# A change to a kernel

A Trainium2 kernel in raw Bass. Each change is traced through the code before it is run; then its result is given, and at the end why.

## The inputs

From the reference program:

~~~python
D_MODEL = 1024
BATCH = 1
SEQ = 512
DEPTH = 2
CHUNK = 64
Q_BLOCK = 128
N_MIXERS = 2
ATTN_HEADS = 8
ATTN_HEAD_DIM = 64
ATTN_WIDTH = ATTN_HEADS * 2 * ATTN_HEAD_DIM
ROPE_DIM = ATTN_HEAD_DIM // 4
ROPE_THETA = 500000.0
CONV_WIDTH = 3
CONV_CH = D_MODEL
D_FF = -(-8 * D_MODEL // (3 * 256)) * 256
ALPHA = (2 * DEPTH) ** 0.25
BETA = (8 * DEPTH) ** -0.25
N_ATTN_LAYERS = (DEPTH + 1) // 2
N_CONV_LAYERS = DEPTH // 2
LN_EPS = 1e-5
NEG_INF = -1e30
DEPTH_2 = 1
N_HEADS_ATTN = 8
N_KV_HEADS = 2
HEAD_DIM_ATTN = 64
ATTN_GROUP = N_HEADS_ATTN // N_KV_HEADS
WINDOW = 128
ATTN_BLOCK = WINDOW
N_REL_BUCKETS = 32
REL_MAX_DISTANCE = 128
N_HEADS_MLSTM = 4
HEAD_DIM_MLSTM = 128
MLSTM_CHUNK = 64
CONV_WIDTH_2 = 5
ATTN_Q_W = N_HEADS_ATTN * HEAD_DIM_ATTN
ATTN_KV_W = N_KV_HEADS * HEAD_DIM_ATTN
MLSTM_W = N_HEADS_MLSTM * HEAD_DIM_MLSTM
MLSTM_GATE_W = 2 * 2 * N_HEADS_MLSTM
MERGE_W = 2 * D_MODEL
D_IN_PROJ = sum(IN_SPLITS)
N_GROUPS = 4
EXPERTS_PER_GROUP = 8
TOP_K_EXPERT = 2
def setup_inputs(seed=0):
    out = dict(first_inputs(seed))
    for name, value in second_inputs(seed + 1).items():
        if name != "x":
            out[name + "_2"] = value
    return out
def setup_inputs(seed=0):
    import zlib
    import numpy as np
    out = dict(_drawn_inputs(seed))
    spreads = {}
    factors = {'attn_lambda_q2': 5.712,
     'attn_subln_g': 2.909,
     'norm1_g_2': 3.376,
     'attn_q_gain_2': 6.664,
     'attn_k_gain_2': 7.375,
     'attn_sink_2': 8.0,
     'mlstm_conv_b_2': 18.733,
     'mlstm_out_gain_2': 4.933,
     'merge_b_2': 7.072,
     'norm2_g_2': 2.704,
     'b_router_group_2': 3.343,
     'b_router_expert_2': 3.149}
    for name, (base, spread) in spreads.items():
        noise = np.random.default_rng([zlib.crc32(name.encode()), seed]).standard_normal(out[name].shape)
        drawn = base * np.exp(spread * noise) if base else spread * noise
        out[name] = __import__('jax').numpy.asarray(drawn.astype(out[name].dtype))
    for name, factor in factors.items():
        out[name] = (out[name] * factor).astype(out[name].dtype)
    return out
~~~

## The kernel

This version passes the check below. Parts that the changes do not touch are left out, as marked.

~~~python
import math
from contextlib import ExitStack, contextmanager
import numpy as np
import concourse.bass as bass
from concourse import mybir
F32 = mybir.dt.float32
F32R = mybir.dt.float32r
I32 = mybir.dt.int32
U32 = mybir.dt.uint32
ALU = mybir.AluOpType
ACT = mybir.ActivationFunctionType
AX_X = mybir.AxisListType.X
P = 128
SEQ = 512
TILES = SEQ // P
D = 1024
DC = D // P
BANKF = 512
HEADS = 8
# ... lines 20 to 26 left out
LN_EPS = 1e-5
# ... lines 28 to 56 left out
RING = 4
U1 = TILES * HEADS
# ... lines 59 to 72 left out
class Count:
    def __init__(self, sem):
        self.sem, self.start, self.n, self.first = sem, 0, 0, 0
    def add(self, k=1):
        self.n += k
        return self.now
    @property
    def now(self):
        return self.start + self.n
    def mod(self, m):
        return (self.first + self.n) % m
# ... lines 84 to 103 left out
def build(nc, A, out):
    ctx = ExitStack()
    with ctx:
# ... lines 107 to 113 left out
        def sem(name):
            return ctx.enter_context(nc.semaphore(name))
# ... lines 116 to 118 left out
        xhi = place("xhi", [P, DC, SEQ], F32R)
        xlo = place("xlo", [P, DC, SEQ], F32R)
# ... lines 121 to 126 left out
        ident = place("ident", [P, P], F32)
# ... lines 128 to 131 left out
        nmax = place("nmax", [P, 2, 2], F32)
        lsum = place("lsum", [P, 2, 2], F32)
# ... lines 134 to 137 left out
        vtok = place("vtok", [P, TILES, D], F32, aa)
        qk = place("qk", [P, 2, TILES, BANKF], F32, aa)
        prob = place("prob", [P, 2, 2, SEQ], F32, aa)
# ... lines 141 to 147 left out
        oss = place("oss", [P, U1], F32, aa)
        orstd = place("orstd", [P, U1], F32, aa)
        rl = place("rl", [P, U1, 2], F32, aa)
        ratio = place("ratio", [P, 2], F32, aa)
        gsub = place("gsub", [P, 2], F32, aa)
# ... lines 153 to 160 left out
        wo_hi = [place(f"wo_hi{i}", [P, 2, BANKF], F32R, [wo_at[i]])[:, :, :] for i in range(RING)]
        wo_lo = [place(f"wo_lo{i}", [P, 2, BANKF], F32R, [wo_at[i] + 4096])[:, :, :] for i in range(RING)]
# ... lines 163 to 251 left out
        before = gb[:, 1, 384:512]
# ... lines 253 to 255 left out
        g3 = place("g3", [P, D], F32, [af[0]])
        assert af[0] + 4096 <= nc.sbuf_usable_end and max(ad[0], at2[0], am[0]) <= nc.sbuf_usable_end
        assert max(aa[0], af[0], ac[0]) <= nc.sbuf_usable_end, (aa[0], af[0], nc.sbuf_usable_end)
        relrows = nc.dram_tensor("relrows", [HEADS, P * NREL], F32, kind="Internal").ap()
        y2d = nc.dram_tensor("y2d", [TOP * SEQ, D], F32, kind="Internal").ap()
        x2d = nc.dram_tensor("x2d", [SEQ, D], F32, kind="Internal").ap()
        ps = ctx.enter_context(nc.psum_tensor("ps", [P, 8, BANKF], F32))
# ... lines 263 to 265 left out
        w_used = sem("w_used")
        acc_free = sem("acc_free")
        tile_full = sem("tile_full")
# ... lines 269 to 281 left out
        rope_done = sem("rope_done")
        qk_turned = sem("qk_turned")
        s_full = sem("s_full")
        max_ready = sem("max_ready")
        exp_done = sem("exp_done")
        a_ready = sem("a_ready")
        a_turned = sem("a_turned")
        at_ready = sem("at_ready")
        o_full = sem("o_full")
        o_kept = sem("o_kept")
        o_sq = sem("o_sq")
# ... lines 293 to 298 stand in the diff
        side_ready = sem("side_ready")
        k_hi = sem("k_hi")
        k_lo = sem("k_lo")
        cw_in = sem("cw_in")
        rel_in = sem("rel_in")
        pool_step = sem("pool_step")
# ... lines 305 to 384 left out
        scr4 = scr[:, :, :].rearrange("p a (b n) -> p (a b) n", n=BANKF)
        def sc2(k, w):
            return scr[:, 0, (k % 2) * 512:(k % 2) * 512 + w]
        def pT2(k, w):
            return scr[:, 1, (k % 2) * 512:(k % 2) * 512 + w]
        cut = gb[:, 1, 0:2 * P].rearrange("p (d t) -> p d t", d=2)
        sw = [scr4, sw1[:, :, :]]
        relkept = qkT[:, HEADS:2 * HEADS, :]
# ... lines 393 to 398 stand in the diff
            pair = [0]
            loads = [Count(w_loaded[s]) for s in range(RING)]
            hi, lo = Count(w_hi), Count(w_lo)
            def slot_free(j, since=None):
                if since is None and j < RING:
                    return
                sp.wait_ge(w_hi, j - RING + 1)
                sp.wait_ge(w_lo, j - RING + 1)
            def load(parts):
                j = pair[0]
                slot_free(j)
                for dst, src in parts(j % RING):
                    sp.dma_start(dst, src).then_inc(w_loaded[j % RING], 16)
                pair[0] += 1
            def moe_loads(sp):
                wx = A["l_expert"]
                sp.wait_ge(w_used, pair[0])
# ... lines 416 to 429 left out
                for t in range(TILES):
                    for k in range(TOP):
                        sp.dma_start(wexp[2 * t + k][:, 0:D], y2d[k * SEQ + t * P:k * SEQ + (t + 1) * P, :]).then_inc(y_in[t], 16)
# ... lines 433 to 436 left out
            def rows_stream(w, chunks, tail, halves):
                steps = [(k, half) for k in range(0, chunks - tail, 2) for half in range(2)]
                steps += [(k, half) for half in halves for k in range(chunks - tail, chunks, 2)]
# ... lines 440 to 445 left out
            def looped(n, parts):
                j0 = pair[0]
                with sp.Fori(0, n) as g:
                    for u in range(RING):
# ... lines 450 to 452 left out
                        for dst, src in parts(g, u, s):
                            sp.dma_start(dst, src).then_inc(w_loaded[s], 16)
# ... lines 455 to 494 left out
        def _(act):
            loads = [Count(w_loaded[s]) for s in range(RING)]
            hi, step = Count(w_hi), Count(act_step)
            used = Count(w_used)
            xthi = Count(xt_hi)
            sd = Count(sd_ready)
            def split(cols=BANKF, dmas=1, behind=RING, dst=None):
                s = hi.mod(RING)
                act.wait_ge(w_loaded[s], loads[s].add(16 * dmas))
                if dst is None and hi.first + hi.n >= RING:
                    act.wait_ge(w_used, hi.now - (behind - 1))
                act.copy(whi[:, s, :, 0:cols] if dst is None else dst, wraw[:, s, :, 0:cols]).then_inc(w_hi, 1)
                hi.add()
            def xt_split(t):
                for b in range(2):
                    act.wait_ge(xt_full, xthi.now + 1)
                    act.copy(xhi[:, 4 * b:4 * b + 4, t * P:(t + 1) * P],
                             ps[:, 2 * t + b, :].rearrange("p (c n) -> p c n", c=4)).then_inc(xt_hi, 1)
                    xthi.add()
            def roots(t, kinds):
                for kind in kinds:
                    act.wait_ge(ms_ready, sd.now + 1)
                    act.activation(rstd[:, t:t + 1], mv[:, t, 1:2], ACT.Sqrt, bias=epsc[:, kind:kind + 1],
                                   scale=1.0 if kind == 0 else 1.0 / D).then_inc(sd_ready, 1)
                    sd.add()
            def norm_tail(next_split, kinds=(0,), order=(0, 1, 2, 3), split_tile=xt_split):
                roots(order[0], kinds)
                roots(order[1], kinds)
                split_tile(order[0])
                split_tile(order[1])
                roots(order[2], kinds)
                for _ in range(RING):
                    next_split()
                split_tile(order[2])
                roots(order[3], kinds)
                split_tile(order[3])
            act.dma_start(ident[:, :], A["c_ident"]).then_inc(const_in, 16)
# ... lines 532 to 536 left out
            act.dma_start(gsub[:, 0:1], A["attn_subln_g"][0].rearrange("(e a) -> e a", a=1)).then_inc(const_in, 16)
            act.dma_start(gb[:, 0, :], A["ln1_g"][0].partition_broadcast(P)).then_inc(gb_in, 16)
            act.dma_start(gb[:, 1, :], A["ln1_b"][0].partition_broadcast(P)).then_inc(gb_in, 16)
            act.dma_start(rows[0:BUCKETS + 1, 0, 0:HEADS], A["l_rel_table"]).then_inc(rel_in, 16)
            act.dma_start(rows[0:BUCKETS + 1, 1, :], A["c_buckets"]).then_inc(rel_in, 16)
            for _ in range(RING):
                split()
            for t in range(TILES):
                xt_split(t)
            act.wait_ge(rel_kept, 2)
            act.dma_start(relrows.rearrange("h (q c) -> q h c", c=NREL), relkept).then_inc(rel_stored, 16)
            for g in range(1, 6):
                for _ in range(4):
# ... lines 550 to 571 stand in the diff
                    act.wait_ge(a_turned, u + 1)
                    if u >= 2:
                        act.wait_ge(o_full, u - 1)
                    act.copy(attnT[:, u % 2, 0:nk], ps[:, 4 + u % 2, 0:nk]).then_inc(at_ready, 1)
                if k >= 4:
                    u = k - 4
                    b, h = divmod(u, HEADS)
                    act.wait_ge(o_kept, u + 1)
                    if u:
# ... lines 581 to 595 stand in the diff
            free.add(6)
            def next_norm(g, b):
                act.dma_start(gb[:, 0, :], g.partition_broadcast(P)).then_inc(gb_in, 16)
                if b is not None:
                    act.dma_start(gb[:, 1, :], b.partition_broadcast(P)).then_inc(gb_in, 16)
            def product_groups(n, dmas, cols, take, keep, next_split):
                per = {c: RING for c in (hi, used)} | {c: 1 for c in (free, kh, side)}
                per |= {c: 16 * dmas for c in loads}
                def body(g, following):
                    for _ in range(RING):
                        following()
                    act.wait_ge(w_used, used.add(RING))
                    act.wait_ge(acc_free, free.now)
                    par = free.mod(2)
                    take(par).then_inc(side_ready, 1)
                    side.add()
                    act.wait_ge(acc_free, free.add())
                    keep(g).then_inc(k_hi, 1)
                    kh.add()
                groups(act, n - 1, per, lambda g: body(g, lambda: split(cols=cols, dmas=dmas)))
                body(n - 1, next_split)
            def ffn(next_split, kinds=(0,)):
                product_groups(
                    FC // 2, 2, BANKF,
                    lambda par: act.activation(scr[:, 0, :], ps[:, 4 * par:4 * par + 2, :].rearrange("p b n -> p (b n)"), ACT.Silu),
                    lambda g: act.copy(hhi[:, bass.ds(g * 2, 2), :].rearrange("p c n -> p (c n)"), scr[:, 1, :]),
                    lambda: split())
                first = hi.now - RING
                for _ in range(FC - 3 * RING):
                    split()
                for i in range(RING):
                    act.wait_ge(w_used, first + 2 * (i + 1))
                    split(dst=down_hi[i])
                for _ in range(RING):
                    split(behind=2 * RING)
                used.add(FC)
                norm_tail(next_split, kinds)
            norm_tail(lambda: split(dmas=2, behind=2 * RING))
            next_norm(A["ln2_g"][0], A["ln2_b"][0])
            ffn(lambda: split(cols=3 * P, dmas=3, behind=2 * RING))
# ... lines 636 to 655 left out
            def root2(cols):
                act.wait_ge(n2_ms, n2s.now + 1)
                act.activation(ds2[:, 0:cols], ds2[:, 0:cols], ACT.Sqrt).then_inc(n2_sd, 1)
# ... lines 659 to 667 left out
            for d in range(2):
                f = slice(64 * d + 32, 64 * d + 36)
                act.wait_ge(gate_arg, d + 1)
                act.activation(rows[f, 1, :], rows[f, 1, :], ACT.Exp).then_inc(gate_exp, 1)
            for d in range(2):
                f = slice(64 * d + 32, 64 * d + 36)
                act.wait_ge(gate_exp, d + 1)
                act.activation(rows[f, 2, :], rows[f, 1, :], ACT.Ln, bias=1.0).then_inc(gate_ln, 1)
# ... lines 676 to 679 left out
            def side_kept(g):
                act.wait_ge(w_used, first + 4 * (g + 1))
# ... lines 682 to 688 left out
            def keep_probs(j):
# ... lines 690 to 694 left out
                act.copy(pT2(j, w), ps[:, 2, 0:w]).then_inc(c2_keptT, 1)
            for k in range(U1 + 2):
# ... lines 697 to 700 left out
                if k < U1:
# ... lines 702 to 706 left out
                    act.activation(sc2(k, w), sc2(k, w), ACT.Exp, bias=nmax[:, 0, k % 2:k % 2 + 1],
                                   accum_out=lsum[:, 0, k % 2:k % 2 + 1]).then_inc(c2_exp, 1)
                    act.activation(lsum[:, 1, k % 2:k % 2 + 1], vecs[:, V_SINK + h:V_SINK + h + 1], ACT.Exp,
                                   bias=nmax[:, 0, k % 2:k % 2 + 1]).then_inc(c2_exp, 1)
# ... lines 711 to 714 left out
                if 10 <= k < 14:
                    for n in range(2 * (k - 10), 2 * (k - 10) + 2):
                        act.wait_ge(conv_done, n + 1)
                        act.activation(qkm[:, n, :], qkm[:, n, :], ACT.Silu, bias=vecs[:, V_CONVB + n:V_CONVB + n + 1]).then_inc(conv_silu, 1)
                if k >= 2 and k % HEADS == 1:
                    n = (k - 2) // HEADS
                    act.wait_ge(c2_out, k - 1)
                    act.copy(q2T[:, :, n * P:(n + 1) * P], ps[:, 3, :].rearrange("p (c n) -> p c n", n=P)).then_inc(ya_kept, 1)
            used.add(4 * len(PARTS))
            act.wait_ge(cols_kept, 2)
            act.activation(enm[:, :, :], enm[:, :, :], ACT.Exp).then_inc(enm_ready, 1)
            def weigh(u):
                h, d = divmod(u, 2)
                act.wait_ge(diag_ready, u + 1)
                for si in range(TILES):
# ... lines 730 to 732 left out
                    if t1 > t0:
                        act.activation(wt[:, si, t0:t1], ps[:, 4 + u % 2, t0:t1], ACT.Exp,
                                       bias=acol[:, si, 64 * d + h:64 * d + h + 1]).then_inc(wt_part, 1)
                    dia = slice(si * P, (si + 1) * P)
                    act.activation(wt[:, si, dia], diag[:, u % 2, dia], ACT.Exp,
                                   bias=acol[:, si, 64 * d + h:64 * d + h + 1]).then_inc(wt_ready, 1)
# ... lines 739 to 762 left out
            act.activation(ds2[:, 16:32], ds2[:, 16:32], ACT.Sqrt, bias=epsc[:, 1:2], scale=1.0 / P).then_inc(hm_sd, 1)
            for h in range(MH):
                act.wait_ge(hm_turned, h + 1)
                act.activation(xhi[:, 4 + h, :], ps[:, 4 + h, :], ACT.Identity, scale=vecs[:, V_OG + h:V_OG + h + 1]).then_inc(ym_hi, 1)
            for half in range(2):
# ... lines 768 to 770 left out
                act.copy(uhi[:, 4 * half:4 * half + 4, :], mgs[:, 4 * half:4 * half + 4, :]).then_inc(u_hi, 1)
# ... lines 772 to 782 left out
            act.activation(earg[:, :, :], earg[:, :, :], ACT.Exp).then_inc(e_exp, 1)
            act.wait_ge(routed, 1)
            more = act.value_load(be[0:1, UNITS:UNITS + 1], min_val=EXPERTS // 2 - 1, max_val=PAIRS - 1)
            def keep_tokens(n):
                act.wait_ge(xg_turned, n + 1)
                act.copy(mx[:, :, :].rearrange("p (b c) n -> p b (c n)", b=2), ps[:, 4:6, :]).then_inc(mx_ready, 1)
# ... lines 789 to 800 left out
        def _(pool):
            lo = Count(w_lo)
            def split(cols=BANKF, dst=None):
                s = lo.mod(RING)
                pool.wait_ge(w_hi, lo.now + 1)
                h, l = dst or (whi[:, s, :, 0:cols], wlo[:, s, :, 0:cols])
                pool.tensor_tensor(l, wraw[:, s, :, 0:cols], h.bitcast(F32), ALU.subtract).then_inc(w_lo, 1)
                lo.add()
            def extra_splits(his, los):
                for dst in zip(his, los):
                    split(dst=dst)
            def splits(n, cols=BANKF):
                with turns(pool, n // RING, {lo: RING}):
                    for _ in range(RING):
                        split(cols)
# ... lines 816 to 822 stand in the diff
            splits(DC * 4, 3 * P)
            extra_splits(cout_hi, cout_lo)
            splits(RING)
            splits(FC // 2 * 4 + FC - 2 * RING)
            extra_splits(down_hi, down_lo)
            splits(RING)
# ... lines 829 to 837 left out
            pool.tensor_tensor(gwlo[:, :, :, 0:4], g4, gwhi[:, :, :, 0:4].bitcast(F32), ALU.subtract).then_inc(gw_split, 1)
            splits(4, 2 * KVW)
            splits(4 * 8)
            pool.wait_ge(w_used, lo.now)
            pool.wait_ge(ya_kept, TILES)
            for u in range(2 * MH):
                if u < 4:
                    pool.tensor_copy(xhi[:, u, :], q2T[:, u, :]).then_inc(ya_hi, 1)
                    pool.wait_ge(ya_hi, u + 1)
                    pool.tensor_tensor(xlo[:, u, :], q2T[:, u, :], xhi[:, u, :].bitcast(F32), ALU.subtract).then_inc(ya_lo, 1)
                else:
                    split()
# ... lines 850 to 854 left out
            pool.tensor_tensor(rwlo[:, :, :], rwraw[:, :, :], rwhi[:, :, :].bitcast(F32), ALU.subtract).then_inc(rw_split, 1)
            pool.wait_ge(w_lo, lo.now)
            pool.wait_ge(w_used, lo.now)
# ... lines 858 to 868 left out
            def column(m, n):
                if steps.n or not isinstance(n, int):
                    pool.wait_ge(idx_now, steps.now)
                pool.tensor_copy(nowi[:, m, 0:1], idx[:, m, bass.ds(n, 1)]).then_inc(idx_now, 1)
                pool.wait_ge(idx_now, steps.add())
                pool.tensor_tensor(mark[:, :], ident[:, 0:1], ident[:, 0:1], ALU.mult).then_inc(idx_now, 1)
# ... lines 875 to 894 left out
        def _(dve):
            step = Count(dve_step)
            used, free, tfull = Count(w_used), Count(acc_free), Count(tile_full)
            ms, xn, xtlo = Count(ms_ready), Count(xn_ready), Count(xt_lo)
            gbs = Count(gb_in)
            def run(ins, count=step):
                ins.then_inc(count.sem, 1)
                dve.wait_ge(count.sem, count.add())
            relk = Count(rel_kept)
            def xt_low(t):
                for b in range(2):
                    dve.wait_ge(xt_hi, xtlo.now + 1)
                    hiv, lov = (x[:, 4 * b:4 * b + 4, t * P:(t + 1) * P] for x in (xhi, xlo))
# ... lines 908 to 913 left out
            def ln_rest(t, last=None):
# ... lines 915 to 920 left out
                dve.wait_ge(sd_ready, ms.now)
# ... lines 922 to 925 left out
            def norm_stage(chunks, half, rest, tail=2 * RING, order=(0, 1, 2, 3)):
                end = used.add(chunks)
                for n, t in enumerate(order[:3]):
                    dve.wait_ge(tile_full, tfull.add())
# ... lines 930 to 932 left out
                    if n:
                        xt_low(order[n - 1])
                t = order[3]
                dve.wait_ge(w_used, end - tail // 2)
                half(t, 0)
                xt_low(order[2])
                dve.wait_ge(w_used, end)
# ... lines 940 to 943 left out
            run(dve.memset(epsc[:, 0:1], LN_EPS))
# ... lines 945 to 952 left out
            def rope(g):
                v = qk[:, g % 2, :, :]
                dve.wait_ge(w_used, used.add(DC // 2))
# ... lines 956 to 962 left out
                run(dve.tensor_tensor(x1, r[:, 0, :, :], r[:, 1, :, :], ALU.subtract))
                run(dve.tensor_tensor(x2, r[:, 2, :, :], r[:, 3, :, :], ALU.add), ropes)
            ropes = Count(rope_done)
            def keep_turned(g):
                dve.wait_ge(qk_turned, g + 1)
                run(dve.tensor_scalar(qkT[:, 4 * g:4 * g + 4, :], ps[:, 4 * (g % 2):4 * (g % 2) + 4, :],
                                      DH ** -0.5 if g < 2 else 1.0, None, ALU.mult), free)
            rope(0)
            for g in range(1, 4):
                if g == 3:
                    dve.wait_ge(rel_stored, 16)
# ... lines 974 to 983 stand in the diff
            run(dve.tensor_reduce(lams[:, 0:2], lamv[:, 0::2, :], AX_X, ALU.add), lp)
            dve.wait_ge(lam_exp, 1)
            run(dve.tensor_tensor(lams[:, 4:5], lams[:, 3:4], lams[:, 2:3], ALU.subtract))
            run(dve.tensor_scalar(lams[:, 5:6], lams[:, 4:5], LAM_INIT, None, ALU.subtract))
            run(dve.tensor_scalar(gsub[:, 1:2], gsub[:, 0:1], 1.0 - LAM_INIT, None, ALU.mult))
            mx, ar, ok = Count(max_ready), Count(a_ready), Count(o_kept)
            oms, onr, olr = Count(oms_ready), Count(on_ready), Count(ol_ready)
            def peak(u):
                nk = (u // HEADS + 1) * P
                bk = 2 * (u % 2)
                dve.wait_ge(s_full, u + 1)
                run(dve.memset(ps[0:CHUNK, bk:bk + 2, nk - CHUNK:nk], NEG))
                run(dve.tensor_reduce(nmax[:, u % 2, :], ps[:, bk:bk + 2, 0:nk], AX_X, ALU.max, negate=True), mx)
            def mix(u):
                nk = (u // HEADS + 1) * P
                q = u % 2
                dve.wait_ge(exp_done, 2 * u + 2)
                run(dve.reciprocal(rl[:, u, :], lsum[:, q, :]))
                run(dve.scalar_tensor_tensor(ratio[:, q:q + 1], lsum[:, q, 0:1], lams[:, 5:6], rl[:, u, 1:2], ALU.mult, ALU.mult))
                if u >= 2:
                    dve.wait_ge(a_turned, u - 1)
                run(dve.scalar_tensor_tensor(attn[:, q, 0:nk], prob[:, q, 1, 0:nk], ratio[:, q:q + 1],
                                             prob[:, q, 0, 0:nk], ALU.mult, ALU.add), ar)
            def keep_o(u):
                b, h = divmod(u, HEADS)
                dve.wait_ge(o_full, u + 1)
                run(dve.tensor_scalar(otok[:, b, h * P:(h + 1) * P], ps[:, 6 + u % 2, 0:P], rl[:, u, 0:1], None, ALU.mult), ok)
            peak(0)
            for k in range(U1 + 3):
                if 1 <= k <= U1:
# ... lines 1014 to 1042 stand in the diff
                def body(g):
                    par = free.mod(2)
                    dve.wait_ge(w_used, used.add(RING))
                    dve.wait_ge(side_ready, side.add())
                    run(make(g, par), free)
                    dve.wait_ge(k_hi, kh.add())
                    run(low(g), kl)
                groups(dve, n, {used: RING, side: 1, kh: 1, free: 1, kl: 1} | per_step, body)
            per_step = {}
            def ffn(rest=ln_rest):
                product_groups(
# ... lines 1054 to 1056 left out
                    lambda g: dve.tensor_tensor(hlo[:, bass.ds(g * 2, 2), :].rearrange("p c n -> p (c n)"), scr[:, 1, :],
                                                hhi[:, bass.ds(g * 2, 2), :].rearrange("p c n -> p (c n)").bitcast(F32),
                                                ALU.subtract))
# ... lines 1060 to 1073 left out
            product_groups(
                DC, gated,
                lambda g: dve.tensor_tensor(ylo[:, bass.ds(g, 1), :].rearrange("p c n -> p (c n)"), scr[:, 1, 0:SEQ],
                                            yhi[:, bass.ds(g, 1), :].rearrange("p c n -> p (c n)").bitcast(F32), ALU.subtract))
            gb_due[0] = 32
            norm_stage(DC, ln_half, ln_rest, order=CONV_ORDER)
            per_step = {}
            def rms_scale(t, gain):
                h, x = hres[:, t, :], scr[:, t % 2, :]
                dve.wait_ge(sd_ready, ms.now)
                run(dve.reciprocal(rstd[:, t:t + 1], rstd[:, t:t + 1]))
# ... lines 1085 to 1098 left out
            def head_norm(v, s, n, cols):
# ... lines 1100 to 1102 left out
                dve.wait_ge(n2_sd, n2m.now)
                run(dve.reciprocal(ds2[:, 0:n], ds2[:, 0:n]))
                return ds2[:, 0:n].unsqueeze(2).to_broadcast([P, n, DH2])
            dve.wait_ge(w_used, used.add(4))
# ... lines 1107 to 1111 left out
            dve.wait_ge(w_used, used.add(4))
# ... lines 1113 to 1158 left out
            dve.wait_ge(w_used, used.add(4))
# ... lines 1160 to 1163 left out
            dve.wait_ge(relb_in, 16 * HEADS)
            for k in range(U1):
# ... lines 1166 to 1170 left out
                if ENDED.get(k) == KM:
                    dve.wait_ge(w_used, first + 4)
                    for b in range(MH):
                        run(dve.tensor_copy(cpad[1][:, b, PADT:PADT + SEQ], ps[:, 4 + b, :]), bf)
                if ENDED.get(k) == VM:
                    dve.wait_ge(w_used, first + 8)
# ... lines 1177 to 1257 left out
            for half in range(2):
                ga_, gm_ = mgs[:, 4 * half:4 * half + 4, :], mgs[:, 8 + 4 * half:12 + 4 * half, :]
                for g in (ga_, gm_):
                    par = free.mod(2)
                    dve.wait_ge(w_used, used.add(2))
# ... lines 1263 to 1334 left out
            mine = rs[:, 3:6:2, 0, :]
# ... lines 1336 to 1392 left out
            for t in range(TILES):
                dve.wait_ge(y_in[t], 32)
                for k in range(TOP):
                    run(dve.scalar_tensor_tensor(hres[:, t, :], wexp[2 * t + k][:, 0:D],
                                                 wk[:, k, t:t + 1], hres[:, t, :], ALU.mult, ALU.add), xn if k else step)
        @block.tensor
        def _(pe):
            pair = Count(w_used)
            xt = Count(xt_full)
            free, klo, xlow, xnr = Count(acc_free), Count(k_lo), Count(xt_lo), Count(xn_ready)
            def pair_ready(ahead=0):
                pe.wait_ge(w_lo, pair.now + 1 + ahead)
            def three(dst, ahi, alo, bhi, blo, start, stop):
                pe.matmul(dst, ahi, bhi, start=start, stop=False)
                pe.matmul(dst, ahi, blo, start=False, stop=False)
                return pe.matmul(dst, alo, bhi, start=False, stop=stop)
            def turn(t, src):
                for c in range(DC):
                    mm = pe.transpose(ps[:, 2 * t + c // 4, (c % 4) * P:(c % 4 + 1) * P], src[:, c * P:(c + 1) * P], ident[:, :])
                    if c % 4 == 3:
                        mm.then_inc(xt_full, 1)
                        xt.add()
            def turn_normed(t, source=None):
                src = source(t) if source else hres[:, t, :]
                for b in range(2):
                    pe.wait_ge(xn_ready, xnr.add())
                    for c in range(4 * b, 4 * b + 4):
# ... lines 1420 to 1426 stand in the diff
                    if u == 2:
                        pe.wait_ge(xt_lo, xlow.now)
                    s = pair.mod(RING)
                    for c in range(2):
                        k = 2 * u + c
                        for t in range(TILES):
                            tok = slice(t * P, (t + 1) * P)
                            mm = three(ps[:, 4 * par + t, 0:cols], xhi[:, k, tok], xlo[:, k, tok],
# ... lines 1435 to 1440 stand in the diff
                    pe.wait_ge(acc_free, free.now - 1)
                for u in range(chunks // 2):
                    pair_ready()
                    if u == 2:
                        pe.wait_ge(xt_lo, xlow.now)
                    s = pair.mod(RING)
                    for c in range(2):
                        k = 2 * u + c
                        for b in range(banks):
                            f = slice(b * P, (b + 1) * P)
                            mm = three(ps[:, 4 * par + b, :], whi[:, s, c, f], wlo[:, s, c, f],
                                       xhi[:, first + k, :], xlo[:, first + k, :], k == 0, k == chunks - 1)
                    mm.then_inc(w_used, 1)
                    pair.add()
                    if between and u == 0:
                        between()
                free.add()
            def ffn(source=None, middle=RING):
                groups(pe, FC // 2, {pair: RING, free: 1}, lambda g: feature_group(4))
                base = klo.now
# ... lines 1461 to 1467 stand in the diff
                        tok = slice(t * P, (t + 1) * P)
                        mm = three(ps[:, 2 * t + half, :], ahi[:, k0 + c, tok], alo[:, k0 + c, tok],
                                   bhi[:, c, :], blo[:, c, :], k0 + c == 0, k0 + c == chunks - 1)
                    return mm
                ring = lambda n: (whi[:, (pair.mod(RING) + n) % RING, :, :], wlo[:, (pair.mod(RING) + n) % RING, :, :])
                pe.wait_ge(acc_free, free.now - 1)
                late = (free.first + free.n - 1) % 2
                if chunks > tail:
                    for tiles in ((2 - 2 * late, 3 - 2 * late), (2 * late, 2 * late + 1)):
                        for n in range(2):
                            pair_ready(n)
                            if tiles[0] == 2 * late:
                                pe.wait_ge(acc_free, free.now)
                            for t in tiles:
                                ready(0, t)
                                mm = products(t, n, 0, *ring(n))
                            if tiles[0] == 2 * late:
                                mm.then_inc(w_used, 1)
                    pair.add(2)
                    for k0 in range(2, chunks - tail, 2):
                        for half in range(2):
                            pair_ready()
                            ready(k0, 0)
                            for t in range(TILES):
                                mm = products(t, half, k0, *ring(0))
                            mm.then_inc(w_used, 1)
                            pair.add()
                ks = range(chunks - tail, chunks, 2)
                steps = [(half, k0) for half in halves for k0 in ks]
                kept = list(extra) + [ring(len(extra) + n) for n in range(RING)] if halves[0] == 1 else [ring(n) for n in range(RING)] + list(extra)
                steps = [(n, half, k0, kept[n]) for n, (half, k0) in enumerate(steps)]
                for p, t in enumerate(order):
                    pe.wait_ge(acc_free, free.now - (1 if chunks <= tail and t // 2 != late else 0))
                    mine = steps if p < 3 else sorted(steps, key=lambda a: (a[1], a[0]))
                    for m, (n, half, k0, (bhi, blo)) in enumerate(mine):
                        if p == 0:
                            pair_ready(n)
                        ready(k0, t)
                        mm = products(t, half, k0, bhi, blo)
                        if p == 3:
# ... lines 1508 to 1515 stand in the diff
                turn_normed(order[3], source)
                pe.wait_ge(xt_lo, xlow.add(2 * TILES) - 1)
            pe.wait_ge(rel_in, 32)
            for h in range(HEADS):
                mm = pe.matmul(ps[:, h, :], rows[0:BUCKETS + 1, 0, h:h + 1].to_broadcast([BUCKETS + 1, P]),
                               rows[0:BUCKETS + 1, 1, :], start=True, stop=True)
                if h % 4 == 3:
                    mm.then_inc(rel_full, 1)
            pe.wait_ge(rel_kept, 2)
            pe.wait_ge(const_in, 16 * 8)
            pe.wait_ge(x_in, 16)
# ... lines 1527 to 1546 stand in the diff
                if u >= 2:
                    pe.wait_ge(exp_done, 2 * (u - 1))
                for c in range(2):
                    part = slice(c * DH, (c + 1) * DH)
# ... lines 1551 to 1556 stand in the diff
                    pe.wait_ge(at_ready, u - 1)
                for j in range(u // HEADS + 1):
                    mm = pe.transpose(ps[:, 4 + u % 2, j * P:(j + 1) * P], attn[:, u % 2, j * P:(j + 1) * P], ident[:, :])
                mm.then_inc(a_turned, 1)
            def values(u):
                b, h = divmod(u, HEADS)
                pe.wait_ge(at_ready, u + 1)
                if u >= 2:
                    pe.wait_ge(o_kept, u - 1)
                for j in range(b + 1):
# ... lines 1567 to 1588 stand in the diff
            row_sums(yhi, ylo, DC, list(zip(cout_hi, cout_lo)), order=CONV_ORDER,
                     ready=lambda k, t: pe.wait_ge(k_lo, base + k + 2))
            klo.add(DC)
            normed = lambda t: scr[:, t % 2, :]
            ffn(normed, middle=6)
            def token_cols(cols):
                if free.first + free.n >= 2:
                    pe.wait_ge(acc_free, free.now - 1)
                token_group(cols)
                free.add()
            token_cols(QW)
            token_cols(2 * KVW)
            def part(g, u, c, banks, token=False):
# ... lines 1602 to 1604 left out
                for b in range(4):
# ... lines 1606 to 1610 left out
                    f = slice(b * P, (b + 1) * P)
                    if token:
                        mm = three(ps[:, banks + b, :], xhi[:, k, f], xlo[:, k, f], whi[:, s, c, :], wlo[:, s, c, :], k == 0, k == DC - 1)
                    else:
                        mm = three(ps[:, banks + b, :], whi[:, s, c, f], wlo[:, s, c, f], xhi[:, k, :], xlo[:, k, :], k == 0, k == DC - 1)
                if c == 1:
                    mm.then_inc(w_used, 1)
                    pair.add()
            pe.wait_ge(acc_free, free.now - 1)
# ... lines 1620 to 1622 left out
            pe.wait_ge(acc_free, free.now)
            pe.wait_ge(n2_done, 1)
            for c in range(4):
                for t in range(TILES):
                    mm = pe.transpose(ps[:, 4 + c, t * P:(t + 1) * P], qn[:, t, c * P:(c + 1) * P], ident[:, :])
# ... lines 1628 to 1742 left out
            row_sums(uhi, ulo, DC, [], normed, halves=(0, 1), middle=2,
                     ready=lambda k, t: pe.wait_ge(u_lo, k // 4 + 1))
            pe.wait_ge(xt_lo, xlow.now)
# ... lines 1746 to 1823 left out
    half, exact = BUCKETS // 2, BUCKETS // 4
# ... lines 1825 to 1851 left out
        np.repeat(a.astype(np.float32).reshape(TILES, P, 1, HALF), 8, axis=2).transpose(1, 0, 2, 3))
# ... lines 1853 to 1896 left out
~~~

## The check

Each version is built for the chip and then run in the instruction-level simulator with its race detector on. The run must end, and the outputs must be finite and agree with the reference within bounds. A version can fail by a data race, a semaphore race, a deadlock, NaN or inf, wrong values, a read of memory that it has not written, or a refusal by the build. The simulator fills memory that was never written with NaN and refuses most reads of bytes that still belong to an earlier tile.

## Change 1, to the kernel above

~~~diff
--- before.py
+++ after.py
@@ -293,6 +293,10 @@
         oms_ready = sem("oms_ready")
         osd_ready = sem("osd_ready")
         on_ready = sem("on_ready")
+        on_front = sem("on_front")
+        on_pool = sem("on_pool")
+        v_kept = sem("v_kept")
+        orecip = sem("orecip")
         on_turned = sem("on_turned")
         oh_ready = sem("oh_ready")
         ol_ready = sem("ol_ready")
@@ -393,6 +397,10 @@
         otok = qk[:, :, :, :].rearrange("p a t n -> p (a t n)").rearrange("p (b d) -> p b d", d=D)
         wq = A["attn_w_qkv"][0].rearrange("(k p) n -> p k n", p=P)
         wo = A["attn_w_o"][0].rearrange("(k p) n -> p k n", p=P)
+        def scaled_o(b, h0, h1):
+            o = otok[:, b, h0 * P:h1 * P].rearrange("p (h e) -> p h e", e=P)
+            r = orstd[:, b * HEADS + h0:b * HEADS + h1].unsqueeze(2).to_broadcast([P, h1 - h0, P])
+            return o, o, r
         block = ctx.enter_context(nc.Block())
         @block.sync
         def _(sp):
@@ -550,22 +558,38 @@
                     split()
             act.wait_ge(lam_prod, 1)
             act.activation(lams[:, 2:4], lams[:, 0:2], ACT.Exp).then_inc(lam_exp, 1)
-            for _ in range(RING):
-                split()
-            act.wait_ge(rope_done, 4)
-            split(dst=wo_hi[0])
-            split(dst=wo_hi[1])
+            def exps(u):
+                nk = (u // HEADS + 1) * P
+                act.wait_ge(max_ready, u + 1)
+                if u >= 2:
+                    act.wait_ge(a_ready, u - 1)
+                for c in range(2):
+                    act.activation(prob[:, u % 2, c, 0:nk], ps[:, 2 * (u % 2) + c, 0:nk], ACT.Exp,
+                                   bias=nmax[:, u % 2, c:c + 1],
+                                   accum_out=lsum[:, u % 2, c:c + 1]).then_inc(exp_done, 1)
+            def keep_turned_o(b):
+                for half in range(2):
+                    act.wait_ge(on_turned, 2 * b + half + 1)
+                    act.activation(xhi[:, 4 * half:4 * half + 4, b * P:(b + 1) * P],
+                                   ps[:, 2 * b + half, :].rearrange("p (c n) -> p c n", c=4),
+                                   ACT.Identity, scale=gsub[:, 1:2]).then_inc(oh_ready, 1)
+            for u in range(4):
+                exps(u)
+            act.wait_ge(w_used, 24)
+            act.copy(vtok[:, 2:4, BANKF:D], ps[:, 6:8, :]).then_inc(v_kept, 1)
             for k in range(U1 + 4):
-                if k < U1:
-                    u = k
-                    nk = (u // HEADS + 1) * P
-                    act.wait_ge(max_ready, u + 1)
-                    if u >= 2:
-                        act.wait_ge(a_ready, u - 1)
-                    for c in range(2):
-                        act.activation(prob[:, u % 2, c, 0:nk], ps[:, 2 * (u % 2) + c, 0:nk], ACT.Exp,
-                                       bias=nmax[:, u % 2, c:c + 1],
-                                       accum_out=lsum[:, u % 2, c:c + 1]).then_inc(exp_done, 1)
+                if 4 <= k < U1:
+                    exps(k)
+                if k in (4, 6, 8, 10):
+                    split()
+                if k == 12:
+                    act.wait_ge(rope_done, 4)
+                    split(dst=wo_hi[0])
+                if k == 14:
+                    split(dst=wo_hi[1])
+                if k == U1:
+                    act.wait_ge(oms_ready, 1)
+                    act.activation(orstd[:, 0:3 * HEADS], oss[:, 0:3 * HEADS], ACT.Sqrt).then_inc(osd_ready, 1)
                 if 1 <= k <= U1:
                     u = k - 1
                     nk = (u // HEADS + 1) * P
@@ -581,15 +605,13 @@
                         act.wait_ge(o_sq, u)
                     act.activation(osq[:, :], otok[:, b, h * P:(h + 1) * P], ACT.Square,
                                    accum_out=oss[:, u:u + 1]).then_inc(o_sq, 1)
+            keep_turned_o(0)
             split(dst=wo_hi[2])
             split(dst=wo_hi[3])
-            act.wait_ge(oms_ready, 1)
-            act.activation(orstd[:, :], oss[:, :], ACT.Sqrt).then_inc(osd_ready, 1)
-            for b in range(TILES):
-                act.wait_ge(on_turned, b + 1)
-                act.activation(xhi[:, :, b * P:(b + 1) * P].rearrange("p (b c) n -> p b c n", b=2),
-                               ps[:, 2 * b:2 * b + 2, :].rearrange("p b (c n) -> p b c n", c=4),
-                               ACT.Identity, scale=gsub[:, 1:2]).then_inc(oh_ready, 1)
+            act.wait_ge(oms_ready, 2)
+            act.activation(orstd[:, 3 * HEADS:4 * HEADS], oss[:, 3 * HEADS:4 * HEADS], ACT.Sqrt).then_inc(osd_ready, 1)
+            for b in range(1, TILES):
+                keep_turned_o(b)
             used.add(24 + 8)
             free, kh = Count(acc_free), Count(k_hi)
             side = Count(side_ready)
@@ -816,7 +838,13 @@
                 for _ in range(n % RING):
                     split(cols)
             splits(6 * 4 + 4)
-            extra_splits(wo_hi, wo_lo)
+            extra_splits(wo_hi[0:2], wo_lo[0:2])
+            pool.wait_ge(orecip, 1)
+            pool.wait_ge(o_kept, 3 * HEADS)
+            pool.tensor_tensor(*scaled_o(0, 4, 8), ALU.mult).then_inc(on_pool, 1)
+            for b in range(1, 3):
+                pool.tensor_tensor(*scaled_o(b, 0, 8), ALU.mult).then_inc(on_pool, 1)
+            extra_splits(wo_hi[2:4], wo_lo[2:4])
             splits(FC // 2 * 4 + FC - 2 * RING)
             extra_splits(down_hi, down_lo)
             splits(RING)
@@ -974,10 +1002,8 @@
                 keep_turned(g - 1)
                 rope(g)
             keep_turned(3)
-            for g in range(4, 6):
-                dve.wait_ge(w_used, used.add(DC // 2))
-                run(dve.tensor_copy(vtok[:, :, (g - 4) * BANKF:(g - 3) * BANKF],
-                                    ps[:, 4 * (g % 2):4 * (g % 2) + 4, :]), free)
+            dve.wait_ge(w_used, used.add(DC // 2))
+            run(dve.tensor_copy(vtok[:, :, 0:BANKF], ps[:, 0:4, :]), free)
             lp = Count(lam_prod)
             for n in range(2):
                 run(dve.tensor_tensor(lamv[:, 2 * n, :], lamv[:, 2 * n, :], lamv[:, 2 * n + 1, :], ALU.mult))
@@ -1014,29 +1040,34 @@
                     mix(k - 1)
                 if k + 1 < U1:
                     peak(k + 1)
+                if k == 2:
+                    dve.wait_ge(w_used, used.add(DC // 2))
+                    run(dve.tensor_copy(vtok[:, 0:2, BANKF:D], ps[:, 4:6, :]), free)
                 if k >= 3:
                     keep_o(k - 3)
+                if k == U1 - 1:
+                    dve.wait_ge(o_sq, 3 * HEADS)
+                    run(dve.tensor_scalar(oss[:, 0:3 * HEADS], oss[:, 0:3 * HEADS], 1.0 / P, LN_EPS, ALU.mult, ALU.add), oms)
+                if k == U1:
+                    dve.wait_ge(osd_ready, 1)
+                    run(dve.reciprocal(orstd[:, 0:3 * HEADS], orstd[:, 0:3 * HEADS]), Count(orecip))
+                    run(dve.tensor_tensor(*scaled_o(0, 0, 4), ALU.mult), Count(on_front))
+            def o_low(b):
+                for half in range(2):
+                    dve.wait_ge(oh_ready, 2 * b + half + 1)
+                    hiv = xhi[:, 4 * half:4 * half + 4, b * P:(b + 1) * P]
+                    lov = xlo[:, 4 * half:4 * half + 4, b * P:(b + 1) * P]
+                    run(dve.scalar_tensor_tensor(lov, ps[:, 2 * b + half, :].rearrange("p (c n) -> p c n", c=4), gsub[:, 1:2],
+                                                 hiv.bitcast(F32), ALU.mult, ALU.subtract), olr)
+            o_low(0)
+            last = slice(3 * HEADS, 4 * HEADS)
             dve.wait_ge(o_sq, U1)
-            run(dve.tensor_scalar(oss[:, :], oss[:, :], 1.0 / P, LN_EPS, ALU.mult, ALU.add), oms)
-            dve.wait_ge(osd_ready, 1)
-            run(dve.reciprocal(orstd[:, :], orstd[:, :]))
-            def scale_o(b):
-                oh = otok[:, b, :].rearrange("p (h e) -> p h e", e=P)
-                run(dve.tensor_tensor(oh, oh, orstd[:, b * HEADS:(b + 1) * HEADS].unsqueeze(2).to_broadcast([P, HEADS, P]), ALU.mult), onr)
-            def o_low(b):
-                dve.wait_ge(oh_ready, b + 1)
-                hiv = xhi[:, :, b * P:(b + 1) * P].rearrange("p (b c) n -> p b c n", b=2)
-                lov = xlo[:, :, b * P:(b + 1) * P].rearrange("p (b c) n -> p b c n", b=2)
-                run(dve.scalar_tensor_tensor(lov, ps[:, 2 * b:2 * b + 2, :].rearrange("p b (c n) -> p b c n", c=4), gsub[:, 1:2],
-                                             hiv.bitcast(F32), ALU.mult, ALU.subtract), olr)
-            scale_o(0)
-            scale_o(1)
-            o_low(0)
-            scale_o(2)
-            o_low(1)
-            scale_o(3)
-            o_low(2)
-            o_low(3)
+            run(dve.tensor_scalar(oss[:, last], oss[:, last], 1.0 / P, LN_EPS, ALU.mult, ALU.add), oms)
+            dve.wait_ge(osd_ready, 2)
+            run(dve.reciprocal(orstd[:, last], orstd[:, last]))
+            run(dve.tensor_tensor(*scaled_o(3, 0, 8), ALU.mult), onr)
+            for b in range(1, TILES):
+                o_low(b)
             norm_stage(DC, ln_half, ln_rest)
             side, kh, kl = Count(side_ready), Count(k_hi), Count(k_lo)
             def product_groups(n, make, low):
@@ -1420,7 +1451,7 @@
                         mm = pe.transpose(ps[:, 2 * t + b, (c % 4) * P:(c % 4 + 1) * P], src[:, c * P:(c + 1) * P], ident[:, :])
                     mm.then_inc(xt_full, 1)
                     xt.add()
-            def token_group(cols=BANKF, chunks=DC):
+            def token_group(cols=BANKF, chunks=DC, between=None):
                 par = free.mod(2)
                 for u in range(chunks // 2):
                     pair_ready()
@@ -1435,6 +1466,8 @@
                                        whi[:, s, c, 0:cols], wlo[:, s, c, 0:cols], k == 0, k == chunks - 1)
                     mm.then_inc(w_used, 1)
                     pair.add()
+                    if between:
+                        between(u)
             def feature_group(banks, chunks=DC, first=0, between=None):
                 par = free.mod(2)
                 if free.first + free.n >= 2:
@@ -1461,7 +1494,7 @@
                 row_sums(hhi, hlo, FC, list(zip(down_hi, down_lo)), source, middle=middle,
                          ready=lambda k, t: pe.wait_ge(k_lo, base + k // 2 + 1))
                 klo.add(FC // 2)
-            def row_sums(ahi, alo, chunks, extra, source=None, ready=None, halves=(1, 0), order=(0, 1, 2, 3), middle=RING):
+            def row_sums(ahi, alo, chunks, extra, source=None, ready=None, halves=(1, 0), order=(0, 1, 2, 3), middle=RING, turn_next=None):
                 tail = RING + len(extra)
                 def products(t, half, k0, bhi, blo):
                     for c in range(2):
@@ -1508,8 +1541,10 @@
                             mm.then_inc(w_used, 1)
                             if m == middle - 1:
                                 turn_normed(order[2], source)
-                    if p < 3:
-                        mm.then_inc(tile_full, 1)
+                        if p < 3 and m == len(mine) - 1:
+                            mm.then_inc(tile_full, 1)
+                        if turn_next and (p, m) in ((0, 3), (0, 7), (1, 3)):
+                            turn_next(2 * p + m // 4 + 1)
                     if p in (1, 2):
                         turn_normed(order[p - 1], source)
                 pair.add(tail)
@@ -1527,20 +1562,6 @@
             for t in range(TILES):
                 turn(t, hres[:, t, :])
             pe.wait_ge(xt_lo, xlow.add(2 * TILES))
-            for g in range(6):
-                if g >= 2:
-                    pe.wait_ge(acc_free, g - 1)
-                token_group()
-                free.add()
-                if 1 <= g <= 4:
-                    q = g - 1
-                    pe.wait_ge(rope_done, q + 1)
-                    for c in range(4):
-                        for t in range(TILES):
-                            mm = pe.transpose(ps[:, 4 * (q % 2) + c, t * P:(t + 1) * P],
-                                              qk[:, q % 2, t, c * P:(c + 1) * P], ident[:, :])
-                    mm.then_inc(qk_turned, 1)
-            pe.wait_ge(acc_free, 6)
             def scores(u):
                 b, h = divmod(u, HEADS)
                 nk = (b + 1) * P
@@ -1551,6 +1572,26 @@
                     mm = pe.matmul(ps[:, 2 * (u % 2) + c, 0:nk], qkT[part, h, b * P:(b + 1) * P],
                                    qkT[part, HEADS + h, 0:nk], start=True, stop=True)
                 mm.then_inc(s_full, 1)
+            def turn_rotated(q):
+                pe.wait_ge(rope_done, q + 1)
+                for c in range(4):
+                    for t in range(TILES):
+                        mm = pe.transpose(ps[:, 4 * (q % 2) + c, t * P:(t + 1) * P],
+                                          qk[:, q % 2, t, c * P:(c + 1) * P], ident[:, :])
+                mm.then_inc(qk_turned, 1)
+            def first_scores(u):
+                if u == 0:
+                    pe.wait_ge(acc_free, 5)
+                if u in (0, 2):
+                    scores(u)
+                    scores(u + 1)
+            for g in range(6):
+                if g >= 2:
+                    pe.wait_ge(acc_free, g - 1)
+                token_group(between=lambda u: turn_rotated(g - 1) if 1 <= g <= 4 and u == 1 else first_scores(u) if g == 5 else None)
+                free.add()
+            pe.wait_ge(acc_free, 6)
+            pe.wait_ge(v_kept, 1)
             def turn_probs(u):
                 pe.wait_ge(a_ready, u + 1)
                 if u >= 2:
@@ -1567,22 +1608,31 @@
                     mm = pe.matmul(ps[:, 6 + u % 2, 0:P], attnT[:, u % 2, j * P:(j + 1) * P],
                                    vtok[:, j, h * P:(h + 1) * P], start=(j == 0), stop=(j == b))
                 mm.then_inc(o_full, 1)
-            scores(0)
             for k in range(U1 + 2):
-                if k + 1 < U1:
+                if 4 <= k + 1 < U1:
                     scores(k + 1)
                 if 1 <= k <= U1:
                     turn_probs(k - 1)
                 if k >= 2:
                     values(k - 2)
-            pe.wait_ge(o_kept, U1)
-            for b in range(TILES):
-                pe.wait_ge(on_ready, b + 1)
-                for h in range(HEADS):
-                    mm = pe.transpose(ps[:, 2 * b + h // 4, (h % 4) * P:(h % 4 + 1) * P], otok[:, b, h * P:(h + 1) * P], ident[:, :])
-                mm.then_inc(on_turned, 1)
-            pe.wait_ge(acc_free, free.now)
-            row_sums(xhi, xlo, DC, list(zip(wo_hi, wo_lo)), halves=(0, 1), ready=lambda k, t: pe.wait_ge(ol_ready, t + 1))
+            def turn_o(b):
+                pe.wait_ge(exp_done, 2 * U1)
+                pe.wait_ge(at_ready, U1)
+                if b == 3:
+                    pe.wait_ge(o_kept, U1)
+                for half in range(2):
+                    if b == 3:
+                        pe.wait_ge(on_ready, 1)
+                    elif b == 0 and half == 0:
+                        pe.wait_ge(on_front, 1)
+                    else:
+                        pe.wait_ge(on_pool, b + 1)
+                    for h in range(4 * half, 4 * half + 4):
+                        mm = pe.transpose(ps[:, 2 * b + half, (h % 4) * P:(h % 4 + 1) * P], otok[:, b, h * P:(h + 1) * P], ident[:, :])
+                    mm.then_inc(on_turned, 1)
+            turn_o(0)
+            row_sums(xhi, xlo, DC, list(zip(wo_hi, wo_lo)), halves=(0, 1), turn_next=turn_o,
+                     ready=lambda k, t: pe.wait_ge(ol_ready, 2 * t + k // 4 + 1))
             ffn()
             groups(pe, DC, {pair: RING, free: 1}, lambda g: feature_group(3))
             base = klo.now
~~~

### Trace

**Step 1, inventory.**
- Semaphores: `on_front`, `on_pool`, `v_kept` and `orecip` are new.
- `scaled_o(b, h0, h1)`: in-place view of `otok` with a broadcast of `orstd`.
- ACT: exps 0..3 are hoisted. It copies banks 6-7 into `vtok[:, 2:4, 512:1024]`. The wo splits move to k=4,6,8,10,12,14. Sqrt becomes 24+8 columns, and turned o is kept by half tile.
- Pool: scales o for tile 0 heads 4-7 and for tiles 1 and 2, between `wo_lo[0:2]` and `wo_lo[2:4]`.
- DVE: `vtok` is kept in parts, `oss`/`orstd` in two ranges, `o_low` by half.
- PE: `token_group` gains `between`; rotated transposes and scores 0..3 go inside groups. `row_sums` gains `turn_next`; `turn_o` replaces the block of o transposes.

**Step 2, rotated transposes inside a group.** Group g writes banks 4*(g%2)..+3. At u=1 of g=1, `turn_rotated(0)` writes banks 0-3 after `rope_done` 1, while the group is in 4-7. At g=4, `turn_rotated(3)` writes 4-7 while the group is in 0-3, after `rope_done` 4. Group 5 then waits `acc_free` 4, which is `keep_turned(3)`. Does rope(g-1) need anything from group g? It waits `w_used` 4g, reached before group g starts. There is no cycle, and the lambda's `g` is consumed in the same trip.

**Step 3, early scores.** In g=5 (banks 4-7), u=0 waits `acc_free` 5. The order of increments is keep_turned 0..3 (1..4), then `ps[:, 0:4, :]` to `vtok` (5). So banks 0-3 are free and all of qkT is kept. Scores(0) and (1) take banks 0-1 and 2-3. At u=2, scores(2) waits `exp_done` 2 and scores(3) waits 4.
Can ACT deliver those? Its splits so far are 4+5*4=24, by the visible loop headers and trailing `split()`; the last ring split needs `w_used` 20. Then `lam_exp`, and exps(0) and (1) need `max_ready` 1 and 2, which are peak(0) and peak(1) at DVE k=0. Both depend only on scores 0 and 1. Pair 24 is already split, so group 5 finishes.

**Step 4, DVE and ACT during that time.** DVE k=1: mix(0) on `exp_done` 2, then peak(2) on `s_full` 3. k=2: mix(1), peak(3), `w_used` 24, copy of banks 4-5, `acc_free` 6. ACT: exps(2) needs `max_ready` 3 and `a_ready` 1; exps(3) needs 4 and 2; then `w_used` 24, banks 6-7, `v_kept`. Is `nmax[:, 0, :]` overwritten early? peak(2) follows mix(0), which waits for both exps of u=0. `lsum` and `prob` are covered by `a_ready` u-1. ACT and DVE read different banks, and PE returns to 4-7 only after `acc_free` 6 and `v_kept` 1. All three parts of vtok are written before values(0): all tokens of columns 0:512, tiles 0-1 and 2-3 of the rest.

**Step 5, joining the steady loop.** PE k=1 turns probs(0), and k=2 adds probs(1) and values(0). At k=3 scores(4) waits `exp_done` 6, already reached. DVE k=3: mix(2) needs `a_turned` 1, peak(4) needs `s_full` 5, keep_o(0) needs `o_full` 1. ACT k=1..3 makes `at_ready` 1..3, and k=4 runs exps(4) on `max_ready` 5 and `a_ready` 3. Nothing waits backwards. A middle trip (k=12) adds `rope_done` 4, long met.

**Step 6, ring order of the wo splits.** ACT hi indices 24..27 go to ring slots at k=4,6,8,10, then 28..31 to `wo_hi[0..3]`. Pool does 28 ring splits, then 0:2, then 2:4, the same order. With halves (0, 1), `kept` is ring 0..3 and then the extras, so `pair_ready(n)` matches. The aliasing behind `wo_at` is in left-out lines; the printed writes only move later, with the `rope_done` wait kept and the last two still after the loop.

**Step 7, first 24 statistics.** DVE k=31 has done keep_o(28) and waits `o_sq` 24, made at ACT k=27. It writes `oss[:, 0:24]`, `oms_ready` 1. ACT k=32 waits for that before turned probs(31); does DVE k=31 need ACT k=32? mix(30) needs exps(30), and keep_o(28) needs values(28) at PE k=30, fed by ACT k=29. No. DVE k=32 needs exps(31) and values(29), then `osd_ready` 1. The reciprocal gives `orecip` 1.
ACT's later Squares accumulate into columns 28 and up, disjoint from 0:24.

**Step 8, the Pool scaling.** Pool waits `orecip` 1 and `o_kept` 24. Might ACT still be squaring those bytes? `orecip` follows `osd_ready` 1, `oms_ready` 1 and `o_sq` 24, so those reads ended. DVE writes tile 0 heads 0-3 and Pool heads 4-7: disjoint. keep_o(30) and (31) write tile 3 only. All operands are SBUF fp32 of shape [P, h, 128], so the Trainium skill's ban on GpSimd touching PSUM is respected. No Pool instruction reads what another wrote here.

**Step 9, turn_o(0) and the stages behind it.** PE waits `exp_done` 64 and `at_ready` 32, so banks 0-5 are drained. Half 0 waits `on_front` 1, half 1 `on_pool` 1. Does Pool sit behind `wo_lo[2]`? No, the scaling comes first. ACT ends its loop on `o_kept` 32, produced at DVE k=34 before `o_low(0)`. Then `keep_turned_o(0)` overwrites xhi, whose qkv reads ended at `w_used` 24. Only then `wo_hi[2]` and `[3]`; PE needs them at n=6 and 7, after turn_o(1), which needs only `on_pool` 2. No loop closes.

**Step 10, row_sums banks.** t=0, half 0, k0=0 waits `ol_ready` 1: `o_low` has read bank 0 and its `oh_ready` wait covers ACT's read. k0=4 waits 2, before any write to bank 1. After m=3 comes turn_o(1) in banks 2-3, after m=7 turn_o(2) in 4-5 with `on_pool` 3. At p=1 (bank 2 first) `ol_ready` 3 is needed; at (1,3) turn_o(3) waits `o_kept` 32 and `on_ready` 1. Last, t=3 waits 7 and then 8; its half-first sort still passes k0=6 before bank 7.
`tile_full` is attached before `turn_next`, to the tile's last product. Other callers get the same increment at `len(mine) - 1`.

**Step 11, DVE and ACT tails.** DVE after `o_low(0)`: `o_sq` 32, `oms_ready` 2, ACT's second Sqrt after wo_hi[3], `osd_ready` 2, scaled tile 3, `on_ready` 1. ACT reaches that Sqrt independently of PE's later tiles. Then o_low(1) needs turn_o(1), and o_low(3) needs turn_o(3) inside p=1. turn_normed(0) comes after p=1, so `norm_stage` behind o_low(3) cannot block it. `oh_ready`, `on_turned` and `ol_ready` reach 8 everywhere.

**Step 12, totals.** DVE `used` still adds 24 and `free` 6, and ACT's `used.add(24 + 8)` is unchanged. Each new semaphore has one incrementing engine. Four more semaphores are small, though the total is not printed.

**Step 13, weighing.** No fault was found. The riskiest new access is Pool's in-place write of otok while ACT is still squaring; `dve.wait_ge(o_sq, 3 * HEADS)`, reached through `orecip`, closes it. The next is tile products sharing banks with turned o, closed by `2 * t + k // 4 + 1`. The forecast is a pass, with residual doubt in the unseen aliasing.

Verdict before the run: it passes the check (chance of passing: 88 in 100).

### Result

The version passed the check. It also gave the right result on a Trainium2 chip.

## Why change 1 passed

A near version deadlocked:

~~~text
DeadlockException: Deadlock detected!
simulate(): machine quiescent with 32 timeline(s) still parked — deadlock:
  core 0 I-1428: parked on SemWait { wait: SyncWait { sync_type: semaphore, id: 140, ant_name: Some("on_turned"), wait_mode: sem_ge_imm, wait_value: Some(7), wait_reg: None }, receive_overhead_ns: 8 }
  core 0 I-2781: parked on SemWait { wait: SyncWait { sync_type: semaphore, id: 104, ant_name: Some("w_hi"), wait_mode: sem_ge_reg, wait_value: None, wait_reg: Some("Pool_tmp_2778") }, receive_overhead_ns: 35 }
[cut]
~~~

From that version to this one:

~~~diff
--- before.py
+++ after.py
@@ -1544,6 +1544,6 @@
                         if p < 3 and m == len(mine) - 1:
                             mm.then_inc(tile_full, 1)
-                        if turn_next and p < 3 and m == middle - 1:
-                            turn_next(p + 1)
+                        if turn_next and (p, m) in ((0, 3), (0, 7), (1, 3)):
+                            turn_next(2 * p + m // 4 + 1)
                     if p in (1, 2):
                         turn_normed(order[p - 1], source)
~~~

The easiest place to break is where tile 3's turned o is issued relative to the first `turn_normed` in `row_sums`. PE executes in program order, and `turn_normed(order[0])` at the end of p=1 waits for `xn_ready`. DVE starts `norm_stage` only after `for b in range(1, TILES)` has run `o_low(3)`, which waits for `oh_ready` 7 and 8. ACT gives those after `on_turned` 7 and 8, so `turn_o(3)` must precede that `turn_normed`. The line `(p, m) in ((0, 3), (0, 7), (1, 3))` calls `turn_next` with 1, 2 and 3, all before the end of p=1.

The near version called `turn_next(p + 1)` at m == 3 for p = 0, 1, 2. At the end of p=1 only tiles 0, 1 and 2 were turned, so `on_turned` stood at 6. The message shows a wait for 7, which is `2 * b + half + 1` for b=3, half=0: ACT in `keep_turned_o(3)`. PE was likely parked on `xn_ready` and DVE likely on `oh_ready` 7. Pool's `w_hi` wait in the message likely follows from ACT, which issues its next splits only after that copy. The rule comes from the code: in-order queues and these waits close a cycle.

The trace in hindsight. The forecast was right. Step 11 decided it: "turn_normed(0) comes after p=1, so `norm_stage` behind o_low(3) cannot block it", with `turn_o(3)` placed inside p=1. That is the ordering which the near version lacked. Step 10 gave the three call points correctly. Step 13 put the greatest risk on the Pool write instead; that access is ordered through `orecip`, but the near version's failure lies in the turn order. The pass settles, for the simulator, the doubt about unseen aliasing in steps 6 and 13, which rested on left-out lines, and the unprinted semaphore total of step 12.

To carry over. When transposes move into a matmul sequence that also issues a later stage's transposes, list on the in-order engine every block that must precede the first wait on that later stage. Then count the semaphore value reached there against what the other engines need before they start that stage.
